# A change to a kernel

A Trainium2 kernel in raw Bass. Each change is traced through the code before it is run; then its result is given, and at the end why.

## The inputs

From the reference program:

~~~python
D_MODEL = 1024
BATCH = 1
SEQ = 256
DEPTH = 1
NORM_EPS = 1e-5
GLA_HEADS = 4
GLA_DK = 128
GLA_DV = 256
GLA_GATE_RANK = 16
GLA_TAU = 16.0
GLA_CHUNK = 64
SWA_Q_HEADS = 16
SWA_KV_HEADS = 2
SWA_GROUP = SWA_Q_HEADS // SWA_KV_HEADS
SWA_HEAD_DIM = 64
SWA_WINDOW = 128
ROPE_THETA = 10000.0
N_EXPERTS = 32
TOP_K = 4
D_FF = D_MODEL
SWIGLU_LIMIT = 7.0
SWIGLU_ALPHA = 1.702
MOE_BLOCK = 256
SPLIT_SIZES = (
    GLA_HEADS * GLA_DK,
    GLA_HEADS * GLA_DK,
    GLA_HEADS * GLA_DV,
    GLA_HEADS * GLA_DV,
    GLA_GATE_RANK,
    SWA_Q_HEADS * SWA_HEAD_DIM,
    SWA_KV_HEADS * SWA_HEAD_DIM,
    SWA_KV_HEADS * SWA_HEAD_DIM,
    D_MODEL,
    D_MODEL,
)
D_IN = sum(SPLIT_SIZES)
kernel_name = "hybrid_gla_swa_sink_moe"
_drawn_inputs = setup_inputs
def setup_inputs(seed: int = 0) -> dict:
    key = jax.random.key(seed)
    ks = jax.random.split(key, 20)
    f32 = jnp.float32
    L = DEPTH
    def nrm(k, shape, scale):
        return jax.random.normal(k, shape, f32) * scale
    return {
        "x": nrm(ks[0], (BATCH, SEQ, D_MODEL), 1.0),
        "g_mix": 1.0 + nrm(ks[1], (L, D_MODEL), 0.02),
        "w_in": nrm(ks[2], (L, D_MODEL, D_IN), D_MODEL ** -0.5),
        "b_in": nrm(ks[3], (L, D_IN), 0.02),
        "w_gla_gate": nrm(ks[4], (L, GLA_GATE_RANK, GLA_HEADS * GLA_DK), GLA_GATE_RANK ** -0.5),
        "b_gla_gate": nrm(ks[5], (L, GLA_HEADS * GLA_DK), 0.5),
        "g_gla_head": 1.0 + nrm(ks[6], (L, GLA_DV), 0.02),
        "w_gla_out": nrm(ks[7], (L, GLA_HEADS * GLA_DV, D_MODEL), (GLA_HEADS * GLA_DV) ** -0.5),
        "sinks": nrm(ks[8], (L, SWA_Q_HEADS), 1.0),
        "w_swa_out": nrm(ks[9], (L, SWA_Q_HEADS * SWA_HEAD_DIM, D_MODEL), (SWA_Q_HEADS * SWA_HEAD_DIM) ** -0.5),
        "w_out": nrm(ks[10], (L, D_MODEL, D_MODEL), D_MODEL ** -0.5),
        "g_ffn": 1.0 + nrm(ks[11], (L, D_MODEL), 0.02),
        "w_router": nrm(ks[12], (L, D_MODEL, N_EXPERTS), D_MODEL ** -0.5),
        "b_router": nrm(ks[13], (L, N_EXPERTS), 0.01),
        "w_e1": nrm(ks[14], (L, N_EXPERTS, D_MODEL, 2 * D_FF), D_MODEL ** -0.5),
        "b_e1": nrm(ks[15], (L, N_EXPERTS, 2 * D_FF), 0.01),
        "w_e2": nrm(ks[16], (L, N_EXPERTS, D_FF, D_MODEL), D_FF ** -0.5),
        "b_e2": nrm(ks[17], (L, N_EXPERTS, D_MODEL), 0.01),
        "g_final": 1.0 + nrm(ks[18], (D_MODEL,), 0.02),
    }
def setup_inputs(seed=0):
    import zlib
    import numpy as np
    out = dict(_drawn_inputs(seed))
    spreads = {}
    factors = {'g_gla_head': 3.36, 'sinks': 3.502, 'b_e1': 8.0, 'b_e2': 8.0, 'g_final': 2.907}
    for name, (base, spread) in spreads.items():
        noise = np.random.default_rng([zlib.crc32(name.encode()), seed]).standard_normal(out[name].shape)
        drawn = base * np.exp(spread * noise) if base else spread * noise
        out[name] = __import__('jax').numpy.asarray(drawn.astype(out[name].dtype))
    for name, factor in factors.items():
        out[name] = (out[name] * factor).astype(out[name].dtype)
    return out
~~~

## The kernel

This version passes the check below. Parts that the changes do not touch are left out, as marked.

~~~python
from contextlib import ExitStack
import numpy as np
import concourse.bass as bass
from concourse import mybir
ALU = mybir.AluOpType
ACT = mybir.ActivationFunctionType
F32 = mybir.dt.float32
F32R = mybir.dt.float32r
BF16 = mybir.dt.bfloat16
U32 = mybir.dt.uint32
I32 = mybir.dt.int32
AX_X = mybir.AxisListType.X
P = 128
D = 1024
SEQ = 256
TT = SEQ // P
KT = D // P
# ... lines 18 to 23 left out
QH, HD = 16, 64
KVW = 256
HALF = HD // 2
# ... lines 27 to 30 left out
NE = 32
TOPK = 4
SLOTS = 64
# ... lines 34 to 37 left out
BW = 512
NSLOT = 16
SLOTW = 2048
# ... lines 41 to 44 left out
CHW = 2 * SLOTW
NCHUNK = NSLOT // 2
# ... lines 47 to 50 left out
EXTRA = 2
HELD = NCHUNK + EXTRA
BLOCKS = ["sq0", "sq1", "skv", "gq", "gk", "gv0", "gv1", "gr0", "gr1", "ga0", "ga1", "gb0", "gb1",
          "glao0", "glao1", "swao0", "swao1", "wo0", "wo1"]
NB = len(BLOCKS)
# ... lines 56 to 62 left out
C_GMIX, C_BQ, C_BK, C_BGA, C_BGB, C_BGATE, C_GFFN, C_BLR = 0, 8, 12, 16, 24, 32, 36, 44
# ... lines 64 to 66 left out
T_ID = 0
T_ONE = T_ID + P
T_SWA = T_ONE + P
T_DIAG = T_SWA + SEQ
T_COS = T_DIAG + 32
T_SIN = T_COS + TT * HALF
T_TRI = T_SIN + TT * HALF
T_IOTA = T_TRI + P
T_THR = T_IOTA + SLOTS
T_HOT = T_THR + PASSES
NTAB = T_HOT + NE
# ... lines 78 to 96 left out
def program(nc, x, wblk, wskv, wgate, cv, rows, brow, tab, wrout, be1, be2, gfin, wexp, out):
    with ExitStack() as ctx:
        def sb(name, shape, dt=F32):
            return ctx.enter_context(nc.sbuf_tensor(name, shape, dt))
        def sem(name):
            return ctx.enter_context(nc.semaphore(name))
# ... lines 103 to 122 stand in the diff
        CV = sb("CV", [P, NCV])
        ROW = sb("ROW", [P, NROW])
        TAB = sb("TAB", [P, NTAB])
        WR = sb("WR", [P, KT, NE])
        BE1 = sb("BE1", [3 * NE, 2 * D], BF16)
        SM = sb("SM", [P, 168])
        NBI = sb("NBI", [P, 1], I32)
# ... lines 130 to 142 left out
        def small(a, n):
            return SM[:, a:a + n]
        S_SS, S_VAR, S_SD, S_RS = small(0, 2), small(2, 2), small(4, 2), small(6, 2)
        S_MX = [small(10 + 4 * b, 4) for b in range(2)]
        S_NM = [small(18 + 4 * b, 4) for b in range(2)]
        S_SUM = [small(26 + 4 * b, 4) for b in range(2)]
        S_DS = [small(34 + 4 * b, 4) for b in range(2)]
        S_ES = [small(42 + 4 * b, 4) for b in range(2)]
        S_DEN = [small(50 + 4 * b, 4) for b in range(2)]
# ... lines 152 to 158 stand in the diff
        S_RG = [small(142 + i, 1) for i in range(TT)]
        S_GT = [small(144 + 4 * i, 4) for i in range(TT)]
        S_SQ = small(158, 4)
        S_PRE = small(162, 1)
        S_CNT, S_CMP, S_NP = small(152, 1), small(153, PASSES), small(157, 1)
        IDX = [sb(f"IDX{i}", [P, 8], U32) for i in range(TT)]
        RSR, DIAG = SIG[:, 0:SEQ], SIG[:, BW:BW + SEQ]
        def feature(t):
            return t[:].rearrange("p i d -> p (i d)").rearrange("p (k t) -> p k t", k=KT)
        def slot(s, rounded=False):
            return slots_R[s][:] if rounded else ring[:, s * SLOTW:(s + 1) * SLOTW]
        HTL, HTL_R = (slot(HTL_SLOT, r).rearrange("p (k t) -> p k t", k=KT) for r in (False, True))
        qT = feature(SQ)
        HT2 = (HT_R[:], HTL_R)
        OB2 = (feature(SQ_R), feature(SQR_R))
# ... lines 174 to 188 stand in the diff
        BE2R = HTf[NE:2 * NE, 0:D].rearrange("p (g w) -> p g w", g=2)
        BE2 = BRW[0:3 * NE, :, SEQ:2 * SEQ].bitcast(BF16)
# ... lines 191 to 197 stand in the diff
        PTf = PTG[:].rearrange("p h b t -> p (h b t)")
        AT = PTf[:, 0:512]
        Y = PTf[:, 512:1024]
        SELG = PTf[:, 1024:1280].rearrange("p (i r c) -> p i r c", i=TT, r=2)
        SEL = PTf[:, 1280:1344].bitcast(BF16).rearrange("p (i c) -> p i c", i=TT)
        SELE = PTf[0:3 * NE, 1344:1376].bitcast(BF16)
        KDf = KD[:].rearrange("p i d -> p (i d)")
# ... lines 205 to 210 stand in the diff
        def bk(b, w=512, p=P):
            return PS[0:p, b, 0:w]
        x_in, ident_in, tab_in, cv_in, row_in = sem("x_in"), sem("ident_in"), sem("tab_in"), sem("cv_in"), sem("row_in")
        wg_in, wr_in, be1_in, be2_in, gfin_in = sem("wg_in"), sem("wr_in"), sem("be1_in"), sem("be2_in"), sem("gfin_in")
# ... lines 215 to 229 left out
            sem("gla_ops"), sem("gla_sc"), sem("gla_pt"), sem("gla_o"), sem("gla_sq"), sem("gla_var"), sem("gla_sd"), sem("gla_oa"))
        gla_zero = sem("gla_zero")
        gr_sig, gr_ready, gr_last = sem("gr_sig"), sem("gr_ready"), sem("gr_last")
        oat_full, oat_hi, oat_lo = sem("oat_full"), sem("oat_hi"), sem("oat_lo")
# ... lines 234 to 246 stand in the diff
        ext_in = [sem(f"ext_in{n}") for n in range(EXTRA)]
        resid_done, cnt_read = sem("resid_done"), sem("cnt_read")
        chunk_used = sem("chunk_used")
        sel_ready, xg_full, xt_ready = sem("sel_ready"), sem("xg_full"), sem("xt_ready")
# ... lines 251 to 258 stand in the diff
        qt_cp, selg_raw, lin_ready = sem("qt_cp"), sem("selg_raw"), sem("lin_ready")
        dve_step, act_step = sem("dve_step"), sem("act_step")
        block = ctx.enter_context(nc.Block())
        def w_slot(u):
            return (u - (NU - len(W_SLOTS))) % len(W_SLOTS)
        def w_unit(u, rounded=False):
            return slot(W_SLOTS[w_slot(u)], rounded)[:, 0:unit_width(u)]
        def h_unit(u, rounded=False):
# ... lines 267 to 291 left out
        def evacuated(eng, u):
            eng.wait_ge(pj_free[u % NPJ], u // NPJ + 1)
        @block.sync
        def _(sp):
            for i in range(TT):
                sp.dma_start(X[:, i, :], x[i * P:(i + 1) * P, :]).then_inc((x_in, x_in1)[i], 16)
            def bias(n):
                sp.dma_start(BRW[:, n % 2, :], brow[n:n + 1, :].partition_broadcast(P)).then_inc(bias_in[n % 2], 16)
            def first_chunk(c):
                s, dst = slot_of(c)
                if c == 0:
                    sp.wait_ge(gla_o, GH)
                    sp.wait_ge(sw_out, NGRP)
# ... lines 305 to 310 left out
                sp.dma_start(dst, wexp[c]).then_inc(slot_in[s], 16)
            early = 0
            for u in range(NU):
                if u >= len(W_SLOTS):
                    multiplied(sp, u - len(W_SLOTS))
                if BLOCKS[u // 2] == "skv":
                    sp.dma_start(w_unit(u), wskv[u % 2]).then_inc(unit_in[w_slot(u)], 16)
                else:
                    sp.dma_start(w_unit(u), wblk[u - 2 * (u >= 6)]).then_inc(unit_in[w_slot(u)], 16)
                if u == 0:
                    sp.dma_start(TAB[:, T_SWA:NTAB], tab[:, T_SWA:NTAB]).then_inc(tab_in, 16)
# ... lines 322 to 333 left out
            def load_body(turn, e0):
                for c in range(UNROLL * CH):
                    s, dst = refill(c)
                    sp.wait_ge(chunk_used, turn * (UNROLL * CH) + c - NCHUNK + 1)
                    sp.dma_start(dst, wexp[e0 * CH + c]).then_inc(slot_in[s], 16)
# ... lines 339 to 351 stand in the diff
                sp.dma_start(dst, wexp[c]).then_inc(slot_in[s], 16)
            with sp.Fori(1, NE // UNROLL) as i:
                load_body(i, i * UNROLL)
            sp.wait_ge(np_ready, 1)
            passes = sp.value_load(NBI[0:1, 0:1], min_val=1, max_val=PASSES)
            with sp.If(passes > 1):
                with sp.Fori(1, passes) as b:
                    with sp.Fori(0, NE // UNROLL) as i:
                        load_body(b * (NE // UNROLL) + i, i * UNROLL)
            for i in range(TT):
                sp.wait_ge(out_ready, i + 1)
                sp.dma_start(out[i * P:(i + 1) * P, BW:D], OUTB[:, i, BW:D]).then_inc(out_done, 16)
                if i == 0:
                    sp.wait_ge(out_a, 1)
                    sp.dma_start(out[0:P, 0:BW], OUTB[:, 0, 0:BW]).then_inc(out_done, 16)
            sp.wait_ge(out_done, 2 * 16 * TT)
        @block.gpsimd
        def _(pool):
# ... lines 370 to 372 left out
            nc.gpsimd.tensor_tensor(w_unit(0, True)[:, half:2 * half], w_unit(0)[:, half:2 * half],
                                    h_unit(0, True)[:, half:2 * half].bitcast(F32), ALU.subtract).then_inc(lo_p, 1)
            pool.dma_start(ROW[:], rows.partition_broadcast(P)).then_inc(row_in, 16)
            pool.dma_start(WG[0:RANK, :], wgate).then_inc(wg_in, 16)
            pool.dma_start(WR[:], wrout).then_inc(wr_in, 16)
            def gr_finish(u):
# ... lines 379 to 381 left out
                nc.gpsimd.tensor_tensor(part, part, SIG[:, m * BW:(m + 1) * BW], ALU.mult).then_inc(gr_half, 1)
                pool.wait_ge(gr_half, u - 13)
# ... lines 384 to 386 left out
            for u in range(NU):
                if u == 21:
                    gr_finish(16)
                if by_pool(u):
                    pool.wait_ge(hi_ready, u + 1)
                    quarter = unit_width(u) // 4
                    for n in range(4):
                        part = slice(n * quarter, (n + 1) * quarter)
                        last = nc.gpsimd.tensor_tensor(w_unit(u, True)[:, part], w_unit(u)[:, part],
                                                       h_unit(u, True)[:, part].bitcast(F32), ALU.subtract)
# ... lines 397 to 414 stand in the diff
            pe.wait_ge(ident_in, 16)
            pe.wait_ge(x_in, 16)
            pe.wait_ge(x_in1, 16)
            for a in range(4):
                for q in range(4):
                    k, i = 2 * a + q // 2, q % 2
                    last = nc.tensor.transpose(PS[:, 4 + a, q * P:(q + 1) * P], X[:, i, k * P:(k + 1) * P], ident)
# ... lines 422 to 625 left out
            def new_x_t(n):
                for i in range(TT):
                    evacuated(pe, 2 * (NB - 2 + n) + i)
                    for k in range(KH * n, KH * (n + 1)):
                        q = 2 * (k % 2) + i
                        last = nc.tensor.transpose(PS[:, 4 + k // 2, q * P:(q + 1) * P], X[:, i, k * P:(k + 1) * P], ident)
                        if i == TT - 1 and k % 2 == 1:
                            last.then_inc(xnT_full, 1)
            def logits(n):
                if n == 0:
                    pe.wait_ge(xnT_ready, 2)
                for k in range(KH * n, KH * (n + 1)):
                    if k % 2 == 0:
                        pe.wait_ge(xnT_ready, k // 2 + 1)
                    for i in range(TT):
                        last = mm(PS[:, 4 + i, 0:NE], xnT[:, k, i * P:(i + 1) * P], WR[:, k, :],
                                  start=(k == 0), stop=(k == KT - 1))
                return last
            pe.wait_ge(wr_in, 16)
            dense(NB - 1, {(0, 1): [lambda: new_x_t(0)], (1, 0): [lambda: logits(0)]})
            def residual(i, n):
                return mm(bk(2 * i + n), ident, X[:, i, n * BW:(n + 1) * BW], start=True, stop=True, skip_group_check=True)
            new_x_t(1)
# ... lines 649 to 663 stand in the diff
                        last = mm(PS[:, 7, k * SLOTS:(k + 1) * SLOTS], XP[n // TT][:, n % TT, k * P:(k + 1) * P],
                                  SEL[:, n % TT, :], start=(n == 0), stop=(n == 3 * TT - 1))
                last.then_inc(xg_full, 1)
            def scatter(i):
                for n in range(2):
                    rows = slice(n * SLOTS, (n + 1) * SLOTS)
                    last = mm(bk(2 * i + n), SELT[rows, i * P:(i + 1) * P], Y[rows, :],
                              start=False, stop=True, skip_group_check=True)
                return last
            def both_halves(b, lhsT, rhs, start, stop):
                for g in range(2):
# ... lines 675 to 683 stand in the diff
            pe.wait_ge(cnt_read, 1)
            def expert(turn, j):
                e = turn * UNROLL + j
                first = isinstance(turn, int)
                def chunk(c):
# ... lines 689 to 692 left out
                    elif first and n < HELD:
                        pe.wait_ge(ext_in[n - NCHUNK], 16)
                        data = (EXT0, EXT1)[n - NCHUNK][:]
                    else:
                        pe.wait_ge(slot_in[s], turn * 48 + 16 * ((n - EXTRA) // NCHUNK + 1))
                    return data
                pe.wait_ge(sele_ready, e + 1)
# ... lines 700 to 703 left out
                pe.wait_ge(xt_ready, e + 1)
                for c in range(CH1):
# ... lines 706 to 711 left out
                    if c == 0:
                        pe.wait_ge(y_ready, e + 1)
                        for g in range(2):
                            last = mm(PS[g * SLOTS:(g + 1) * SLOTS, 6, :], SELE, BE2[:, g, :], start=True, stop=False)
                    last.then_inc(chunk_used, 1)
                pe.wait_ge(sel_ready, e + 2)
# ... lines 718 to 723 stand in the diff
                scatter(0)
                pe.wait_ge(act_ready, e + 2)
                for q in range(4):
                    last = nc.tensor.transpose(PS[:, 4, q * P:(q + 1) * P], LIN[:, q * P:(q + 1) * P], ident)
# ... lines 728 to 752 left out
        def _(act):
            fn = nc.scalar.activation
            steps = [0]
            def link(ins):
                steps[0] += 1
                ins.then_inc(act_step, 1)
                act.wait_ge(act_step, steps[0])
            def split(u):
# ... lines 761 to 763 left out
                fn(h_unit(u, True), w_unit(u), ACT.Copy).then_inc(hi_ready, 1)
            act.dma_start(TAB[:, 0:T_SWA], tab[:, 0:T_SWA]).then_inc(ident_in, 16)
            act.dma_start(CV[:], cv).then_inc(cv_in, 16)
            def preload(func):
                fn(S_PRE, TAB[:, T_ID:T_ID + 1], func).then_inc(act_step, 1)
# ... lines 769 to 772 left out
            for i in range(TT):
                act.wait_ge((x_in, x_in1)[i], 16)
                fn(SQ[:, i, :], X[:, i, :], ACT.Square, accum_out=S_SS[:, i:i + 1]).then_inc(ssq0, 1)
            act.wait_ge(var0, 1)
            fn(S_SD, S_VAR, ACT.Sqrt).then_inc(sd0, 1)
            split(0)
            for a in range(4):
                act.wait_ge(ht_raw, 2 * (a + 1))
                fn(HT_R[:, 2 * a:2 * a + 2, :], HTL[:, 2 * a:2 * a + 2, :], ACT.Copy).then_inc(ht_hi, 1)
# ... lines 782 to 787 left out
            fn(LRT[0:RANK, :], PS[0:RANK, 3, 0:SEQ], ACT.Identity, bias=col(C_BLR, p=RANK)).then_inc(lr_ready, 1)
# ... lines 789 to 805 left out
            fn(W1, W1, ACT.Ln, bias=1.0).then_inc(gate_sp, 1)
# ... lines 807 to 809 left out
            for a in range(2):
                act.wait_ge(qt_full, a + 1)
                fn(qT[:, 2 * a:2 * a + 2, :], PS[:, 4 + a, :].rearrange("p (k t) -> p k t", k=2), ACT.Copy).then_inc(qt_cp, 1)
            split(13)
            def swa_exp(n):
# ... lines 815 to 817 left out
                for hh in range(HG):
                    fn(SS[:, q, hh, 0:ns], SS[:, q, hh, 0:ns], ACT.Exp, bias=S_NM[q][:, hh:hh + 1],
                       accum_out=S_SUM[q][:, hh:hh + 1])
                fn(S_ES[q], S_DS[q], ACT.Exp).then_inc(sw_exp, 1)
            def swa_pt(n):
                i = n // (NGRP // TT)
                act.wait_ge(sw_t, n + 1)
                fn(PTS[:, n % 2, 0:2, 0:(i + 1) * P],
                   PS[:, 6, :].rearrange("p (h s) -> p h s", h=2)[:, :, 0:(i + 1) * P], ACT.Copy).then_inc(sw_ptA, 1)
            def gr_sigmoid(u):
# ... lines 828 to 831 left out
                fn(SIG[:, m * BW:(m + 1) * BW], GR[:, m, n * BW:(n + 1) * BW], ACT.Sigmoid).then_inc(gr_sig, 1)
            def block_decays():
# ... lines 834 to 837 left out
                fn(v0[:, :, P:SEQ], b0[:, :, P:SEQ], ACT.Exp, scale=1.0 / TAU).then_inc(decay_out, 1)
                for n, w in ((2, W1), (3, W2)):
                    act.wait_ge(decay_in, n)
                    fn(w, w, ACT.Exp, scale=1.0 / TAU).then_inc(decay_out, 1)
            def near_decays():
                act.wait_ge(decay_in, 4)
                act.wait_ge(decay_out, 1)
                fn(B, TMP, ACT.Exp, scale=1.0 / TAU).then_inc(decay_out, 1)
                act.wait_ge(decay_out, 4)
                fn(TMP, TMP, ACT.Exp, scale=-1.0 / TAU).then_inc(decay_out, 1)
# ... lines 848 to 859 left out
            def high_t(dst, full, done):
                for a in range(4):
                    act.wait_ge(full, a + 1)
                    fn(dst[:, 2 * a:2 * a + 2, :], PS[:, 4 + a, :].rearrange("p (k t) -> p k t", k=2), ACT.Copy).then_inc(done, 1)
# ... lines 864 to 871 left out
            for h in range(GH):
                act.wait_ge(gla_o, h + 1)
                act.wait_ge(gla_sq, TT * h)
                for i in range(TT):
                    fn(PS[:, 3, i * GDV:(i + 1) * GDV], PS[:, 4 + h, i * GDV:(i + 1) * GDV], ACT.Square,
                       accum_out=S_GS[:, TT * h + i:TT * h + i + 1]).then_inc(gla_sq, 1)
            act.wait_ge(gla_var, 1)
            fn(S_GSD, S_GVAR, ACT.Sqrt).then_inc(gla_sd, 1)
# ... lines 880 to 887 left out
            for c in range(2):
                act.wait_ge(mix_ready, c + 1)
                fn(MIX2[0][:, 2 * c:2 * c + 2, :].rearrange("p k t -> p (k t)"), MIX[c], ACT.Copy).then_inc(mix_hi, 1)
            split(NU - 3)
            split(NU - 2)
            for c in range(2, 4):
                act.wait_ge(mix_ready, c + 1)
# ... lines 895 to 914 stand in the diff
            act.wait_ge(np_ready, 1)
            passes = act.value_load(NBI[0:1, 0:1], min_val=1, max_val=PASSES)
            with act.Fori(0, passes) as b:
                with act.Fori(0, NE) as e:
                    done = b * NE + e
                    act.wait_ge(glu_ready, done + 1)
                    fn(SGM, GLU, ACT.Sigmoid, scale=ALPHA).then_inc(sgm_ready, 1)
                    act.wait_ge(at_full, done + 1)
# ... lines 923 to 928 stand in the diff
            preload(ACT.Sqrt)
            def squares(i):
                act.wait_ge(moe_done, i + 1)
                for n in range(2):
                    fn(OUTB[:, i, n * BW:(n + 1) * BW], bk(2 * i + n), ACT.Square,
                       accum_out=S_SQ[:, 2 * i + n:2 * i + n + 1]).then_inc(ssqf, 1)
            def root(i):
                act.wait_ge(varf, i + 1)
                fn(S_SD[:, i:i + 1], S_VAR[:, i:i + 1], ACT.Sqrt).then_inc(sdf, 1)
            def first_half(i):
                act.wait_ge(rsf, i + 1)
                act.wait_ge(xg_ready, 2 * i + 1)
                fn(OUTB[:, i, 0:BW], X[:, i, 0:BW], ACT.Copy, scale=S_RS[:, i:i + 1]).then_inc(out_a, 1)
# ... lines 942 to 948 left out
            act.dma_start(out[P:2 * P, 0:BW], OUTB[:, 1, 0:BW]).then_inc(out_done, 16)
        @block.vector
        def _(dve):
            v = nc.vector
            steps = [0]
            def link(ins):
                steps[0] += 1
                ins.then_inc(dve_step, 1)
                dve.wait_ge(dve_step, steps[0])
            def mean_eps(ssq, var, n, count_sem, count, done):
                dve.wait_ge(count_sem, count)
                v.tensor_scalar(var, ssq, 1.0 / n, EPS, ALU.mult, ALU.add).then_inc(done, 1)
            def rest(u):
                dve.wait_ge(hi_ready, u + 1)
                v.tensor_tensor(w_unit(u, True), w_unit(u), h_unit(u, True).bitcast(F32), ALU.subtract).then_inc(lo_v, 1)
# ... lines 964 to 967 left out
            for i in range(TT):
                v.tensor_scalar(DIAG[:, i * P:(i + 1) * P], ident, S_RS[:, i:i + 1], None, ALU.mult).then_inc(diag_ready, 1)
# ... lines 970 to 972 left out
            for a in range(4):
# ... lines 974 to 977 left out
                if a == 1 or a == 3:
                    for n in range(a - 1, a + 1):
                        dve.wait_ge(ht_hi, n + 1)
                        v.tensor_tensor(HT2[1][:, 2 * n:2 * n + 2, :], HTL[:, 2 * n:2 * n + 2, :],
                                        HT_R[:, 2 * n:2 * n + 2, :].bitcast(F32), ALU.subtract).then_inc(ht_ready, 1)
                if a == 1:
                    half = unit_width(0) // 2
                    dve.wait_ge(hi_ready, 1)
                    v.tensor_tensor(w_unit(0, True)[:, 0:half], w_unit(0)[:, 0:half],
                                    h_unit(0, True)[:, 0:half].bitcast(F32), ALU.subtract).then_inc(lo_v, 1)
            rest(2)
            def bias_part(part, dst, raw, base, done):
                places = [dst[(base + n) % 3 * NE:((base + n) % 3 + 1) * NE] for n in range(3)]
                if part == 2:
                    v.tensor_copy(places[0], raw).then_inc(done, 1)
# ... lines 993 to 1002 left out
            def token_major(u, dst, w, done=None):
# ... lines 1004 to 1007 left out
                v.tensor_tensor(dst, bk(u % NPJ, w), BRW[:, n % 2, 0:w], ALU.add).then_inc(pj_free[u % NPJ], 1)
            cos = TAB[:, T_COS:T_COS + TT * HALF].rearrange("p (i d) -> p i d", i=TT)
            sin = TAB[:, T_SIN:T_SIN + TT * HALF].rearrange("p (i d) -> p i d", i=TT)
            def rotate(src, dst, n, i, done):
# ... lines 1012 to 1024 left out
                last.then_inc(done, 1)
                dve.wait_ge(done, i + 1)
# ... lines 1027 to 1031 left out
            dve.wait_ge(tab_in, 16)
# ... lines 1033 to 1160 left out
            def rest_t(pair, full, done):
                dve.wait_ge(full, 4)
                for a in range(4):
                    hi = pair[0][:, 2 * a:2 * a + 2, :].bitcast(F32)
# ... lines 1165 to 1168 left out
                    v.tensor_tensor(pair[1][:, 2 * a:2 * a + 2, :], PS[:, 4 + a, :].rearrange("p (k t) -> p k t", k=2), hi,
                                    ALU.subtract).then_inc(done, 1)
# ... lines 1171 to 1208 left out
            for i in (13, 14):
                for half in range(2):
# ... lines 1211 to 1213 left out
                    v.tensor_tensor(MIX[c], bk(u % NPJ), MIX[c], ALU.mult).then_inc(pj_free[u % NPJ], 1)
# ... lines 1215 to 1218 left out
            def mix_rest(c):
                dve.wait_ge(mix_hi, c + 1)
                v.tensor_tensor(MIX2[1][:, 2 * c:2 * c + 2, :].rearrange("p k t -> p (k t)"), MIX[c],
                                MIX2[0][:, 2 * c:2 * c + 2, :].bitcast(F32).rearrange("p k t -> p (k t)"),
                                ALU.subtract).then_inc(mix_lo, 1)
            for i in (15, 16):
                for half in range(2):
# ... lines 1226 to 1228 left out
                    v.tensor_tensor(GB[c], bk(u % NPJ), GB[c], ALU.mult).then_inc(pj_free[u % NPJ], 1)
                    evacuated(dve, u)
                    v.tensor_tensor(MIX[c], MIX[c], GB[c], ALU.add).then_inc(mix_ready, 1)
# ... lines 1232 to 1238 left out
            v.memset(SELT[0:SLOTS, :], 0.0).then_inc(selT_a, 1)
            v.memset(SELT[SLOTS:P, :], 0.0).then_inc(selT_b, 1)
            gffn = col(C_GFFN, KT)
            for i in (17, 18):
                for m in range(TT):
# ... lines 1244 to 1246 left out
                    v.tensor_tensor(xs, bk(u % NPJ), xs, ALU.add).then_inc(pj_free[u % NPJ], 1)
                if i == 18:
                    dve.wait_ge(ssq1, 2 * TT)
                    link(v.tensor_reduce(S_SS, S_SQ.rearrange("p (i n) -> p i n", i=TT), AX_X, ALU.add))
                    v.tensor_scalar(S_VAR, S_SS, 1.0 / D, EPS, ALU.mult, ALU.add).then_inc(var1, 1)
                for a in range(2 * (i - 17), 2 * (i - 16)):
                    dve.wait_ge(xnT_full, a + 1)
                    v.tensor_tensor(xnT[:, 2 * a:2 * a + 2, :], PS[:, 4 + a, :].rearrange("p (k t) -> p k t", k=2),
# ... lines 1255 to 1291 stand in the diff
                return a.broadcast_to([P, a.shape[1], SLOTS])
            def spread2(a):
                return a.unsqueeze(3).broadcast_to([P, TT, 2, SLOTS])
            def hot(a):
# ... lines 1296 to 1303 stand in the diff
            link(last)
            v.tensor_reduce(S_CNT, PS[:, 4, 2 * NE:3 * NE], AX_X, ALU.max).then_inc(cnt_read, 1)
            dve.wait_ge(cnt_read, 1)
# ... lines 1307 to 1315 stand in the diff
            link(last)
            for i in range(TT):
                last = v.tensor_scalar(S_GT[i], S_EG[i], S_RG[i], None, ALU.mult)
            link(last)
# ... lines 1320 to 1327 stand in the diff
            with dve.Fori(0, passes) as b:
                with dve.Fori(0, NE) as e:
                    done = b * NE + e
                    dve.wait_ge(chunk_used, done * CH + 1)
                    v.tensor_tensor(SEL, iota, spread(RK[:, :, bass.ds(done + 1, 1)]), ALU.is_equal).then_inc(sel_ready, 1)
                    v.tensor_tensor(SELG, iota2, spread2(RK[:, :, bass.ds(done, 1)]), ALU.is_equal).then_inc(selg_raw, 1)
                    v.tensor_copy(SELE, hot(bass.ds(T_HOT + (e + 1) % NE, 1))).then_inc(sele_ready, 1)
                    dve.wait_ge(selg_raw, done + 1)
                    v.tensor_tensor(SELG, SELG, spread2(GT_[:, :, bass.ds(e, 1)]), ALU.mult).then_inc(selg_ready, 1)
                    dve.wait_ge(chunk_used, done * CH + CH1)
                    dve.wait_ge(act_ready, done + 1)
                    v.tensor_scalar(GLU, bk(4), LIMIT, None, ALU.min).then_inc(glu_ready, 1)
                    v.tensor_scalar(LIN, bk(5), -LIMIT, LIMIT, ALU.max, ALU.min).then_inc(u_read, 1)
                    dve.wait_ge(glu_ready, done + 1)
                    dve.wait_ge(u_read, done + 1)
                    v.scalar_tensor_tensor(LIN, LIN, 1.0, GLU, ALU.add, ALU.mult).then_inc(lin_ready, 1)
# ... lines 1344 to 1351 stand in the diff
            dve.wait_ge(gfin_in, 16)
            for i in range(TT):
                dve.wait_ge(moe_done, i + 1)
                for n in range(2):
                    dve.wait_ge(ssqf, 2 * i + max(n, i) + 1)
# ... lines 1357 to 1363 stand in the diff
                dve.wait_ge(rsf, i + 1)
                dve.wait_ge(xg_ready, 2 * i + 2)
                v.tensor_scalar(OUTB[:, i, BW:D], X[:, i, BW:D], S_RS[:, i:i + 1], None, ALU.mult).then_inc(out_ready, 1)
def kernel(**inputs):
# ... lines 1368 to 1431 left out
~~~

## The check

Each version is built for the chip and then run in the instruction-level simulator with its race detector on. The run must end, and the outputs must be finite and agree with the reference within bounds. A version can fail by a data race, a semaphore race, a deadlock, NaN or inf, wrong values, a read of memory that it has not written, or a refusal by the build. The simulator fills memory that was never written with NaN and refuses most reads of bytes that still belong to an earlier tile.

## Change 1, to the kernel above

~~~diff
--- before.py
+++ after.py
@@ -103,20 +103,25 @@
         shapes = {"HT": [P, KT, SEQ], "GV": [P, TT, D], "GR": [P, TT, D], "SQ": [P, TT, D], "SQR": [P, TT, D]}
         with ExitStack() as rounded:
             slots_R = [rounded.enter_context(nc.sbuf_tensor(f"slot{n}_R", [P, SLOTW], F32R)) for n in range(NSLOT)]
-            HT_R, GV_R, GR_R, SQ_R, SQR_R = [
-                rounded.enter_context(nc.sbuf_tensor(name + "_R", shape, F32R)) for name, shape in shapes.items()]
+            HT_R, GV_R, GR_R = [
+                rounded.enter_context(nc.sbuf_tensor(name + "_R", shapes[name], F32R)) for name in ("HT", "GV", "GR")]
+            rounded.enter_context(nc.sbuf_tensor("not_rounded", [P, 3 * D], F32R))
+            SQ_R, SQR_R = [
+                rounded.enter_context(nc.sbuf_tensor(name + "_R", shapes[name], F32R)) for name in ("SQ", "SQR")]
         ring = sb("ring", [P, NSLOT * SLOTW])
         EXT0 = sb("EXT0", [P, CHW])
         HT = EXT0[:, 0:SLOTW].rearrange("p (k t) -> p k t", k=KT)
         GV = EXT0[:, SLOTW:CHW].rearrange("p (i d) -> p i d", i=TT)
-        GR = sb("GR", shapes["GR"])
+        GRX = sb("GRX", [P, 5 * D])
+        GR = GRX[:, 0:2 * D].rearrange("p (i d) -> p i d", i=TT)
+        EXT1 = GRX[:, D:5 * D]
+        X = GRX[:, 2 * D:4 * D].rearrange("p (i d) -> p i d", i=TT)
+        KVRAW = GRX[:, 4 * D:4 * D + TT * KVW].rearrange("p (i d) -> p i d", i=TT)
+        KD = GRX[:, 4 * D + TT * KVW:5 * D].rearrange("p (i d) -> p i d", i=TT)
         SQ = sb("SQ", shapes["SQ"])
         SQR = sb("SQR", shapes["SQR"])
-        EXT1 = sb("EXT1", [P, CHW])
-        X = EXT1[:, 0:SLOTW].rearrange("p (i d) -> p i d", i=TT)
-        SIG = EXT1[:, SLOTW:SLOTW + D]
-        KVRAW = EXT1[:, SLOTW + D:SLOTW + D + TT * KVW].rearrange("p (i d) -> p i d", i=TT)
-        KD = EXT1[:, CHW - TT * 4 * HD:CHW].rearrange("p (i d) -> p i d", i=TT)
+        SIG = sb("SIG", [P, D])
+        TRIB = sb("TRIB", [P, 2, P], BF16)
         KTT = sb("KTT", [P, 2, SEQ])
         PTG = sb("PTG", [P, GH, 3, P])
         BRW = sb("BRW", [P, 2, BW])
@@ -152,7 +157,8 @@
         S_RD = [small(58 + 4 * b, 4) for b in range(2)]
         S_GS, S_GVAR, S_GSD, S_GRS = small(66, 8), small(74, 8), small(82, 8), small(90, 8)
         S_V8 = [small(98 + 8 * i, 8) for i in range(TT)]
-        S_IF = [small(114 + 8 * i, 8) for i in range(TT)]
+        S_RP = SM[:, 114:118].bitcast(BF16).rearrange("p (i n) -> p i n", i=TT)
+        S_RE = small(120, 2)
         S_NV = [small(130 + i, 1) for i in range(TT)]
         S_EG = [small(132 + 4 * i, 4) for i in range(TT)]
         S_ES4 = [small(140 + i, 1) for i in range(TT)]
@@ -174,15 +180,16 @@
         OA2 = (feature(GV_R), feature(GR_R))
         MIX2 = OA2
         HTf = HT[:].rearrange("p k t -> p (k t)")
-        xn = GV
         xnT = HT
         GRf = GR[:].rearrange("p i d -> p (i d)")
         RK = GRf[:, 0:TT * 129].rearrange("p (i e) -> p i e", i=TT)
         GT_ = GRf[:, 264:264 + TT * NE].rearrange("p (i e) -> p i e", i=TT)
         LG = GRf[:, 328:328 + TT * NE].rearrange("p (i e) -> p i e", i=TT)
-        MK = GRf[:, 392:392 + TT * NE].rearrange("p (i e) -> p i e", i=TT)
+        MK = GRf[:, 392:392 + TT * NE // 2].bitcast(BF16).rearrange("p (i e) -> p i e", i=TT)
         OH = GRf[:, 456:456 + TT * TOPK * NE].rearrange("p (i k e) -> p i k e", i=TT, k=TOPK)
         BIG = GRf[:, 712:712 + TT * NE].rearrange("p (i e) -> p i e", i=TT)
+        GF = GRX[:, 4 * D:5 * D]
+        RSP = TAB[:, T_SWA:T_SWA + TT * 3 * P // 2].bitcast(BF16).rearrange("p (i n m) -> p i n m", i=TT, n=3)
         KVf = KVRAW[:].rearrange("p i d -> p (i d)")
         OG = OH
         BE1R = HTf[0:NE, :]
@@ -191,7 +198,7 @@
         SQRf = SQR[:].rearrange("p i d -> p (i d)")
         SQf = SQ[:].rearrange("p i d -> p (i d)")
         XP = [a.bitcast(BF16).rearrange("p (i d) -> p i d", i=TT)
-              for a in (SQRf[:, 0:D], SQRf[:, D:2 * D], GRf[:, D:2 * D])]
+              for a in (SQRf[:, 0:D], SQRf[:, D:2 * D], SIG[:])]
         REST = SQf.rearrange("p (i d) -> p i d", i=TT)
         XT = SQf[:, 0:512].rearrange("p (k c) -> p k c", k=KT)
         GLU, LIN, SGM = SQf[:, 512:1024], SQf[:, 1024:1536], SQf[:, 1536:2048]
@@ -205,6 +212,7 @@
         KTf = KTT[:].rearrange("p g t -> p (g t)")
         MIX = [SIG[:, 0:BW], SIG[:, BW:D], KVf, KDf]
         GB = [PTf[:, 0:BW], PTf[:, BW:D], PTf[:, D:D + BW], KTf]
+        GRS = KTf.rearrange("p (k c) -> p k c", k=KT)
         SELT = BRW[:, 0, 0:SEQ]
         OUTB = GV
         PS = ctx.enter_context(nc.psum_tensor("PS", [P, 8, 512], F32))
@@ -234,13 +242,13 @@
         obt_full, obt_hi, obt_lo = sem("obt_full"), sem("obt_hi"), sem("obt_lo")
         sw_s, sw_masked, sw_max, sw_exp = sem("sw_s"), sem("sw_masked"), sem("sw_max"), sem("sw_exp")
         sw_t, sw_ptA, sw_ptV, sw_o, sw_out = sem("sw_t"), sem("sw_ptA"), sem("sw_ptV"), sem("sw_o"), sem("sw_out")
-        x_in1, lg_read = sem("x_in1"), sem("lg_read")
+        x_in1 = sem("x_in1")
         rsf, xg_ready, out_a = sem("rsf"), sem("xg_ready"), sem("out_a")
-        ht_lo_p, gr_half, be2_ready, ssqh, rp1, rp2 = (
-            sem("ht_lo_p"), sem("gr_half"), sem("be2_ready"), sem("ssqh"), sem("rp1"), sem("rp2"))
+        gr_half, be2_ready, tri_ready = sem("gr_half"), sem("be2_ready"), sem("tri_ready")
+        rsp_in, rsp_ready, rsb_full, grs_ready = sem("rsp_in"), sem("rsp_ready"), sem("rsb_full"), sem("grs_ready")
         mix_ready, mix_hi, mix_lo = sem("mix_ready"), sem("mix_hi"), sem("mix_lo")
-        ssq1, var1, sd1, xn_ready, xnT_full, xnT_ready, lg_full = (
-            sem("ssq1"), sem("var1"), sem("sd1"), sem("xn_ready"), sem("xnT_full"), sem("xnT_ready"), sem("lg_full"))
+        ssq1, var1, sd1, xnT_full, xnT_ready, lg_full = (
+            sem("ssq1"), sem("var1"), sem("sd1"), sem("xnT_full"), sem("xnT_ready"), sem("lg_full"))
         top_ready, eg_ready, mask_ready, rank_full, gat_ready, gatT_full, gatT_ready, np_ready = (
             sem("top_ready"), sem("eg_ready"), sem("mask_ready"), sem("rank_full"), sem("gat_ready"), sem("gatT_full"), sem("gatT_ready"), sem("np_ready"))
         slot_in = [sem(f"slot_in{s}") for s in range(NCHUNK)]
@@ -251,8 +259,8 @@
         u_read, glu_ready, sgm_ready, act_ready = sem("u_read"), sem("glu_ready"), sem("sgm_ready"), sem("act_ready")
         y_ready, at_full, at_ready = sem("y_ready"), sem("at_full"), sem("at_ready")
         selg_ready, selT_full, selT_a, selT_b = sem("selg_ready"), sem("selT_full"), sem("selT_a"), sem("selT_b")
-        sele_ready, xp1, rest1, xp2, xp3, be1_ready = (
-            sem("sele_ready"), sem("xp1"), sem("rest1"), sem("xp2"), sem("xp3"), sem("be1_ready"))
+        sele_ready, be1_ready = sem("sele_ready"), sem("be1_ready")
+        xp1, rest1, xp2, xp3 = sem("xp1"), sem("rest1"), sem("xp2"), sem("xp3")
         moe_done, xf_ready, ssqf, varf, sdf, out_ready, out_done = (
             sem("moe_done"), sem("xf_ready"), sem("ssqf"), sem("varf"), sem("sdf"), sem("out_ready"), sem("out_done"))
         scattered = sem("scattered")
@@ -339,13 +347,11 @@
             for c in range(EARLY, NCHUNK):
                 first_chunk(c)
             sp.wait_ge(lg_full, 1)
-            sp.wait_ge(xp1, 2)
-            sp.wait_ge(rest1, 1)
-            sp.wait_ge(rp1, 1)
             sp.dma_start(EXT0[:], wexp[NCHUNK]).then_inc(ext_in[0], 16)
             sp.wait_ge(resid_done, 1)
             sp.wait_ge(ssq1, 2 * TT)
-            sp.dma_start(EXT1[:], wexp[NCHUNK + 1]).then_inc(ext_in[1], 16)
+            sp.wait_ge(xp3, 2 * TT)
+            sp.dma_start(EXT1, wexp[NCHUNK + 1]).then_inc(ext_in[1], 16)
             for c in range(HELD, UNROLL * CH):
                 s, dst = refill(c)
                 sp.wait_ge(chunk_used, c - (HELD if c < HELD + NCHUNK else NCHUNK) + 1)
@@ -397,18 +403,25 @@
                     last.then_inc(lo_p, 1)
                 if u == 17:
                     pool.wait_ge(row_in, 16)
+                    pool.wait_ge(tab_in, 16)
+                    nc.gpsimd.tensor_copy(TRIB[:, 0, :], TAB[:, T_TRI:T_TRI + P]).then_inc(tri_ready, 1)
+                    nc.gpsimd.memset(TRIB[:, 1, :], 1.0).then_inc(tri_ready, 1)
                 if u in (19, 20):
                     gr_finish(u - 5)
                 if u == 27:
                     multiplied(pool, GATES_DONE - 1)
                     pool.dma_start(BE1R, be1).then_inc(be1_in, 16)
                     pool.dma_start(BE2R, be2.rearrange("e (g w) -> e g w", g=2)).then_inc(be2_in, 16)
-            pool.wait_ge(xp1, 1)
-            nc.gpsimd.tensor_tensor(REST[:, 1, :], xn[:, 1, :], XP[0][:, 1, :], ALU.subtract).then_inc(rp1, 1)
-            pool.wait_ge(xp2, 1)
-            nc.gpsimd.tensor_tensor(XP[2][:, 1, :], REST[:, 1, :], XP[1][:, 1, :], ALU.subtract).then_inc(rp2, 1)
+            for q in range(2 * TT):
+                x_part = X[:, q % 2, q // 2 * BW:(q // 2 + 1) * BW]
+                hi, mid, lo = (xp[:, q % 2, q // 2 * BW:(q // 2 + 1) * BW] for xp in XP)
+                left = REST[:, q % 2, q // 2 * BW:(q // 2 + 1) * BW]
+                pool.wait_ge(xp1, q + 1)
+                nc.gpsimd.tensor_tensor(left, x_part, hi, ALU.subtract).then_inc(rest1, 1)
+                pool.wait_ge(xp2, q + 1)
+                nc.gpsimd.tensor_tensor(lo, left, mid, ALU.subtract).then_inc(xp3, 1)
             pool.wait_ge(chunk_used, HELD)
-            pool.dma_start(SIG[:], gfin.partition_broadcast(P)).then_inc(gfin_in, 16)
+            pool.dma_start(GF, gfin.partition_broadcast(P)).then_inc(gfin_in, 16)
         @block.tensor
         def _(pe):
             mm = nc.tensor.matmul
@@ -649,15 +662,21 @@
             residual(0, 0)
             logits(1).then_inc(lg_full, 1)
             residual(1, 0)
-            tri, ones = TAB[:, T_TRI:T_TRI + P], TAB[:, T_ONE:T_ONE + P]
+            residual(0, 1)
+            residual(1, 1).then_inc(resid_done, 1)
+            tri, ones = TRIB[:, 0, :], TRIB[:, 1, :]
+            pe.wait_ge(tri_ready, 2)
             pe.wait_ge(mask_ready, 1)
             mm(PS[:, 4, 0:NE], tri, MK[:, 0, :], start=True, stop=True)
             mm(PS[:, 4, NE:2 * NE], tri, MK[:, 1, :], start=True, stop=False)
             mm(PS[:, 4, NE:2 * NE], ones, MK[:, 0, :], start=False, stop=True)
             mm(PS[:, 4, 2 * NE:3 * NE], ones, MK[:, 0, :], start=True, stop=False)
             mm(PS[:, 4, 2 * NE:3 * NE], ones, MK[:, 1, :], start=False, stop=True).then_inc(rank_full, 1)
-            residual(0, 1)
-            residual(1, 1).then_inc(resid_done, 1)
+            def gather_scale():
+                for n in range(3 * TT):
+                    last = mm(PS[:, 5, SEQ:SEQ + SLOTS], RSP[:, n % TT, n // TT, :], SEL[:, n % TT, :],
+                              start=(n == 0), stop=(n == 3 * TT - 1))
+                last.then_inc(rsb_full, 1)
             def gather():
                 for k in range(KT):
                     for n in range(3 * TT):
@@ -675,9 +694,11 @@
                     last = mm(PS[g * SLOTS:(g + 1) * SLOTS, b, :], lhsT, rhs[:, g * 512:(g + 1) * 512],
                               start=start, stop=stop)
                 return last
-            pe.wait_ge(xp3, 1)
-            pe.wait_ge(rp2, 1)
+            pe.wait_ge(rsp_ready, 1)
             pe.wait_ge(sel_ready, 1)
+            gather_scale()
+            pe.wait_ge(xp2, 2 * TT)
+            pe.wait_ge(xp3, 2 * TT)
             gather()
             pe.wait_ge(be1_ready, 1)
             pe.wait_ge(be2_ready, 1)
@@ -718,6 +739,7 @@
                 gather()
                 pe.wait_ge(selg_ready, e + 1)
                 pe.wait_ge(u_read, e + 1)
+                gather_scale()
                 for i in range(TT):
                     last = nc.tensor.transpose(PS[:, 5, i * P:(i + 1) * P], SELG[:, i], ident)
                 last.then_inc(selT_full, 1)
@@ -895,20 +917,30 @@
                 fn(MIX2[0][:, 2 * c:2 * c + 2, :].rearrange("p k t -> p (k t)"), MIX[c], ACT.Copy).then_inc(mix_hi, 1)
             split(NU - 1)
             preload(ACT.Sqrt)
-            for u in range(2 * NB - 4, 2 * NB):
-                n, i = (u - 2 * NB + 4) // 2, u % 2
-                evacuated(act, u)
-                fn(SQ[:, i, n * BW:(n + 1) * BW], X[:, i, n * BW:(n + 1) * BW], ACT.Square,
-                   accum_out=S_SQ[:, 2 * i + n:2 * i + n + 1]).then_inc(ssq1, 1)
+            def x_part(t, q):
+                return t[:, q % 2, q // 2 * BW:(q // 2 + 1) * BW]
+            def square(q):
+                evacuated(act, 2 * NB - 4 + q)
+                n, i = q // 2, q % 2
+                fn(x_part(SQ, q), x_part(X, q), ACT.Square, accum_out=S_SQ[:, 2 * i + n:2 * i + n + 1]).then_inc(ssq1, 1)
+            def high(q):
+                fn(x_part(XP[0], q), x_part(X, q), ACT.Copy).then_inc(xp1, 1)
+            def middle(q):
+                act.wait_ge(rest1, q + 1)
+                fn(x_part(XP[1], q), x_part(REST, q), ACT.Copy).then_inc(xp2, 1)
+            for q in range(2 * TT):
+                square(q)
+                if q < 3:
+                    act.wait_ge(ssq1, q + 1)
+                    high(q)
+                    middle(q)
             act.wait_ge(var1, 1)
             fn(S_SD, S_VAR, ACT.Sqrt).then_inc(sd1, 1)
-            for n, i in enumerate((1, 0)):
-                act.wait_ge(xn_ready, n + 1)
-                fn(XP[0][:, i, :], xn[:, i, :], ACT.Copy).then_inc(xp1, 1)
-            act.wait_ge(rp1, 1)
-            fn(XP[1][:, 1, :], REST[:, 1, :], ACT.Copy).then_inc(xp2, 1)
-            act.wait_ge(rest1, 1)
-            fn(XP[1][:, 0, :], REST[:, 0, :], ACT.Copy).then_inc(xp2, 1)
+            act.wait_ge(ssq1, 2 * TT)
+            high(2 * TT - 1)
+            middle(2 * TT - 1)
+            act.wait_ge(rsp_in, 1)
+            fn(RSP, S_RP[:, :, 0:3].unsqueeze(3).broadcast_to([P, TT, 3, P]), ACT.Copy).then_inc(rsp_ready, 1)
             for i in range(TT):
                 act.wait_ge(top_ready, i + 1)
                 fn(S_EG[i], S_V8[i][:, 0:TOPK], ACT.Exp, bias=S_NV[i], accum_out=S_ES4[i]).then_inc(eg_ready, 1)
@@ -923,6 +955,7 @@
                     fn(AT, bk(4), ACT.Copy).then_inc(at_ready, 1)
                     act.wait_ge(selT_full, done + 1)
                     act.wait_ge(scattered, done + 1)
+                    act.wait_ge(grs_ready, done + 2)
                     fn(SELT[0:SLOTS, :], PS[0:SLOTS, 5, 0:SEQ], ACT.Copy).then_inc(selT_a, 1)
                     act.wait_ge(chunk_used, done * CH + CH)
                     fn(Y, bk(6), ACT.Copy).then_inc(y_ready, 1)
@@ -1255,37 +1288,37 @@
                                     gffn[:, 2 * a:2 * a + 2].unsqueeze(2).broadcast_to([P, 2, SEQ]), ALU.mult).then_inc(xnT_ready, 1)
             dve.wait_ge(sd1, 1)
             link(v.reciprocal(S_RS, S_SD))
-            def norm(i):
-                v.tensor_scalar(xn[:, i, :], X[:, i, :], S_RS[:, i:i + 1], None, ALU.mult).then_inc(xn_ready, 1)
-            norm(1)
+            rs, left = (a.unsqueeze(2) for a in (S_RS, S_RE))
+            link(v.tensor_copy(S_RP[:, :, 0:1], rs))
+            link(v.tensor_tensor(left, rs, S_RP[:, :, 0:1], ALU.subtract))
+            link(v.tensor_copy(S_RP[:, :, 1:2], left))
+            v.tensor_tensor(S_RP[:, :, 2:3], left, S_RP[:, :, 1:2], ALU.subtract).then_inc(rsp_in, 1)
             dve.wait_ge(lg_full, 1)
             for i in range(TT):
                 last = v.scalar_tensor_tensor(LG[:, i, :], PS[:, 4 + i, 0:NE], S_RS[:, i:i + 1],
                                               ROW[:, R_ROUTER:R_ROUTER + NE], ALU.mult, ALU.add)
-            last.then_inc(lg_read, 1)
-            norm(0)
-            dve.wait_ge(lg_read, 1)
+            link(last)
             for i in range(TT):
                 last = v.max(S_V8[i], LG[:, i, :])
             link(last)
             for i in range(TT):
-                v.tensor_scalar(S_NV[i], S_V8[i][:, 0:1], -1.0, None, ALU.mult).then_inc(top_ready, 1)
                 last = v.max_index(IDX[i][:], S_V8[i], LG[:, i, :])
             link(last)
+            top = [P, TT, TOPK, NE]
+            experts = TAB[:, T_IOTA:T_IOTA + NE].unsqueeze(1).broadcast_to([P, TOPK, NE])
             for i in range(TT):
-                last = v.tensor_copy(S_IF[i], IDX[i][:])
+                last = v.tensor_tensor(OH[:, i], experts, IDX[i][:, 0:TOPK].unsqueeze(2).broadcast_to([P, TOPK, NE]),
+                                       ALU.is_equal)
             link(last)
-            top = [P, TT, TOPK, NE]
-            experts = TAB[:, T_IOTA:T_IOTA + NE].unsqueeze(1).unsqueeze(1).broadcast_to(top)
-            indices = SM[:, 114:114 + 8 * TT].rearrange("p (i k) -> p i k", i=TT)[:, :, 0:TOPK]
-            link(v.tensor_tensor(OH, experts, indices.unsqueeze(3).broadcast_to(top), ALU.is_equal))
-            v.tensor_reduce(MK, OH.rearrange("p i k e -> p i e k"), AX_X, ALU.add).then_inc(mask_ready, 1)
-            dve.wait_ge(xp1, 2)
-            v.tensor_tensor(REST[:, 0, :], xn[:, 0, :], XP[0][:, 0, :], ALU.subtract).then_inc(rest1, 1)
+            v.tensor_reduce(MK, OH.rearrange("p i k e -> p i e k"), AX_X, ALU.max).then_inc(mask_ready, 1)
+            for i in range(TT):
+                v.tensor_scalar(S_NV[i], S_V8[i][:, 0:1], -1.0, None, ALU.mult).then_inc(top_ready, 1)
             dve.wait_ge(mask_ready, 1)
             link(v.tensor_scalar(BIG, MK, -1e6, 1e6, ALU.mult, ALU.add))
             dve.wait_ge(rank_full, 1)
             link(v.tensor_tensor(RK[:, :, 0:NE], BIG, PS[:, 4, 0:TT * NE].rearrange("p (i e) -> p i e", i=TT), ALU.add))
+            x_bank = PS[:, 7, :].rearrange("p (k c) -> p k c", k=KT)
+            scale_bank = PS[:, 5, SEQ:SEQ + SLOTS].unsqueeze(1).broadcast_to([P, KT, SLOTS])
             iota = TAB[:, T_IOTA:T_IOTA + SLOTS].unsqueeze(1).broadcast_to([P, TT, SLOTS])
             iota2 = TAB[:, T_IOTA:T_IOTA + SLOTS].unsqueeze(1).unsqueeze(1).broadcast_to([P, TT, 2, SLOTS])
             def spread(a):
@@ -1296,8 +1329,11 @@
                 return TAB[0:3 * NE, a].broadcast_to([3 * NE, SLOTS])
             v.tensor_tensor(SEL, iota, spread(RK[:, :, 0:1]), ALU.is_equal).then_inc(sel_ready, 1)
             v.tensor_copy(SELE, hot(slice(T_HOT, T_HOT + 1))).then_inc(sele_ready, 1)
-            dve.wait_ge(xp2, 2)
-            v.tensor_tensor(XP[2][:, 0, :], REST[:, 0, :], XP[1][:, 0, :], ALU.subtract).then_inc(xp3, 1)
+            dve.wait_ge(rsb_full, 1)
+            v.tensor_tensor(GRS, scale_bank, spread(gffn.unsqueeze(2)), ALU.mult).then_inc(grs_ready, 1)
+            dve.wait_ge(grs_ready, 1)
+            dve.wait_ge(xg_full, 1)
+            v.tensor_tensor(XT, x_bank, GRS, ALU.mult).then_inc(xt_ready, 1)
             v.memset(RK[:, :, PASSES * NE:PASSES * NE + 1], 1e6)
             for b in range(1, PASSES):
                 last = v.tensor_scalar(RK[:, :, b * NE:(b + 1) * NE], RK[:, :, 0:NE], float(-b * SLOTS), None, ALU.add)
@@ -1307,9 +1343,6 @@
             link(v.tensor_scalar(S_CMP, TAB[:, T_THR:T_THR + PASSES], S_CNT, None, ALU.is_lt))
             link(v.tensor_reduce(S_NP, S_CMP, AX_X, ALU.add))
             v.tensor_copy(NBI[:], S_NP).then_inc(np_ready, 1)
-            x_bank = PS[:, 7, :].rearrange("p (k c) -> p k c", k=KT)
-            dve.wait_ge(xg_full, 1)
-            v.tensor_tensor(XT, x_bank, spread(gffn.unsqueeze(2)), ALU.mult).then_inc(xt_ready, 1)
             dve.wait_ge(eg_ready, TT)
             for i in range(TT):
                 last = v.reciprocal(S_RG[i], S_ES4[i])
@@ -1320,8 +1353,7 @@
             gates = SM[:, 144:144 + 4 * TT].rearrange("p (i k) -> p i k", i=TT)
             link(v.tensor_tensor(OG, OH, gates.unsqueeze(3).broadcast_to(top), ALU.mult))
             link(v.tensor_reduce(GT_, OG.rearrange("p i k e -> p i e k"), AX_X, ALU.add))
-            dve.wait_ge(xp3, 1)
-            dve.wait_ge(rp2, 1)
+            dve.wait_ge(xp3, 2 * TT)
             v.memset(LIN, 0.0).then_inc(act_ready, 1)
             dve.wait_ge(np_ready, 1)
             passes = dve.value_load(NBI[0:1, 0:1], min_val=1, max_val=PASSES)
@@ -1344,8 +1376,12 @@
                     dve.wait_ge(lin_ready, done + 1)
                     dve.wait_ge(sgm_ready, done + 1)
                     v.tensor_tensor(LIN, LIN, SGM, ALU.mult).then_inc(act_ready, 1)
+                    dve.wait_ge(rsb_full, done + 2)
+                    dve.wait_ge(selT_full, done + 1)
+                    v.tensor_tensor(GRS, scale_bank, spread(gffn.unsqueeze(2)), ALU.mult).then_inc(grs_ready, 1)
+                    dve.wait_ge(grs_ready, done + 2)
                     dve.wait_ge(xg_full, done + 2)
-                    v.tensor_tensor(XT, x_bank, spread(gffn.unsqueeze(2)), ALU.mult).then_inc(xt_ready, 1)
+                    v.tensor_tensor(XT, x_bank, GRS, ALU.mult).then_inc(xt_ready, 1)
                     dve.wait_ge(selT_full, done + 1)
                     dve.wait_ge(scattered, done + 1)
                     v.tensor_copy(SELT[SLOTS:P, :], PS[SLOTS:P, 5, 0:SEQ]).then_inc(selT_b, 1)
@@ -1357,7 +1393,7 @@
                     if n == 1 - i:
                         link(v.tensor_tensor(S_SS[:, i:i + 1], S_SQ[:, 2 * i:2 * i + 1], S_SQ[:, 2 * i + 1:2 * i + 2], ALU.add))
                         v.tensor_scalar(S_VAR[:, i:i + 1], S_SS[:, i:i + 1], 1.0 / D, EPS, ALU.mult, ALU.add).then_inc(varf, 1)
-                    v.tensor_tensor(X[:, i, n * BW:(n + 1) * BW], bk(2 * i + n), SIG[:, n * BW:(n + 1) * BW],
+                    v.tensor_tensor(X[:, i, n * BW:(n + 1) * BW], bk(2 * i + n), GF[:, n * BW:(n + 1) * BW],
                                     ALU.mult).then_inc(xg_ready, 1)
                 dve.wait_ge(sdf, i + 1)
                 v.reciprocal(S_RS[:, i:i + 1], S_SD[:, i:i + 1]).then_inc(rsf, 1)
~~~

### Trace

1. Diff in order.
- Layout: GR, EXT1, X, KVRAW and KD become views of GRX [P,5*D]. SIG and TRIB become tensors. A pad of 3*D enters the rounded stack.
- Views: S_RP, S_RE, bf16 MK, GF, RSP (over TAB), GRS (over KTT) and XP[2] on SIG.
- Semaphores: six names go, five come.
- SP: EXT0 keeps only `lg_full`; EXT1 gains `xp3`.
- Pool: fills TRIB, computes four rest/low quarters, loads gfin into GF.
- PE: residuals move ahead of the rank matmuls, which become bf16; `gather_scale` writes bank 5, columns 256:320.
- ACT: squares interleave with high/middle copies; RSP broadcast; a `grs_ready` wait.
- DVE: splits S_RS, changes the one-hot code, computes GRS, multiplies XT by GRS; the tail reads GF.

2. Do the rounded aliases still line up? Rounded order is 16 slots, HT 2048, GV 2048, GR 2048, pad 3072, SQ, SQR. Plain order is ring, EXT0 4096, GRX 5120, SQ, SQR. GR_R takes GRX 0:2048, the pad 2048:5120, and SQ_R meets SQ. EXT1 is 1024:5120, exactly CHW = 4096. X is 2048:4096, KVRAW 4096:4608, KD 4608:5120. The views agree.

3. Space. GR plus EXT1 was 6144 words; GRX plus SIG is 6144. TRIB adds 512 bytes. NCV and NROW are left out, so a total cannot be formed. Printed sizes (ring 131072, EXT0 16384, GRX and SIG 24576, SQ and SQR 16384, KTT 2048, PTG 6144, BRW 4096, BE1 4096, WR 1024, SM 672, TAB about 3600, TRIB 512) reach about 210.6 thousand bytes, against roughly 212,992 by the Trainium skill's SBUF page. This stays a small open risk.

4. Does the EXT1 load overwrite live data? It covers GR's upper half, X, KVRAW and KD. PE reads X in the transposes and four residuals; `resid_done` is on the last. MIX2[1] in GR_R is read by earlier wo matmuls, and the TensorE page says matmuls complete in program order. ACT's X reads end with high(3), pool's with the fourth `left`. `sp.wait_ge(xp3, 2 * TT)` follows both. RK, GT_, OH and BIG end at GRf 776, below 1024. EXT0 no longer holds xn, and its xnT reader is covered by `lg_full`.

5. XP quarters. q=0: ACT squares SQ part 0, waits ssq1 1, copies high, xp1=1. Pool writes REST part 0 over that square, rest1=1; ACT copies middle, xp2=1; pool writes low into SIG, xp3=1. q=2 uses row 0, columns 512:1024. q=3: the square runs first, then DVE makes var1, ACT the root, then high and middle. Is there a cycle? DVE waits ssq1 4 after evacuating units 36 and 37; pool needs, among others, ACT's earlier splits. None appears. SIG's old MIX data has been split before wo matmuls can yield evacuated unit 34.

6. XT overlays REST. DVE writes it after `xg_full`, and PE's first gather waits xp2 4 and xp3 4. The LIN memset also waits xp3 4. Both overlays close.

7. RSP takes 2*3*128/2 = 384 words from T_SWA. SWA 256, DIAG 32, COS 64 and SIN 64 end at +416, where TRI begins. TRI, IOTA, THR and HOT survive. S_RP is eight bf16 values as [2,4]; elements 0, 1, 2 are written with links before `rsp_in`, and ACT reads 0:3 only. The three parts sum to the fp32 scale closely.

8. TRIB: pool waits tab_in 16, copies TRI, memsets ones; PE waits tri_ready 2. MK is written by a max reduce over 0/1 values to bf16, exact and not an accumulating low-precision add. IDX uint32 enters `is_equal` directly; the VectorE page says integer operands are converted to fp32, and indices below 32 are exact.

9. Residuals moved earlier: banks 0 to 3. `new_x_t(1)` waits for evacuation of units 36 and 37, and DVE evacuates in order, so the projection banks are free and X is complete.

10. First gather_scale: may bank 5 still be read as logits? `sel_ready` follows the LG read on DVE. PE writes 256:320 with n=0..5, parts (n//2) and rows (n%2), giving rs of the chosen token on all partitions. Could expert 0's bias matmuls overwrite bank 5 before GRS reads it, since the SELT memsets already satisfy selT 1? DVE places GRS and its self-wait before S_CNT, whose `cnt_read` PE awaits before any expert. Closed. The gather producing `xg_full` precedes that wait, so DVE's XT does not block cnt_read.

11. Loop trip done=0: PE runs gather, waits u_read 1, then gather_scale gives rsb_full=2, clearing bank 5 bits only after GLU/LIN reads. Transposes fill 0:256, selT_full=1. DVE waits rsb_full 2 and selT_full 1, so PE has left bank 5 when GRS is read. ACT waits grs_ready 2 before reading bank 5; the SELT halves then use different quadrants, legal by the PSUM page. Middle trip done=15 needs rsb_full 17, grs_ready 17. Last trip of a first pass, done=31, needs 33; initial 1 plus 32 gives 33.

12. Cycle check in that trip: DVE incremented act_ready before waiting rsb_full, and PE's gather_scale needs only sel_ready, selg_ready and u_read, all earlier on DVE. PE's LIN transposes can proceed. ACT holds selT_a until GRS, which needs nothing from ACT's later instructions. GRS overwrite: xt_ready e+1 precedes PE's gather_scale, hence rsb_full, so the old XT read is finished. The next bank 5 bias write has its exact wait in left-out lines; selT_b follows GRS on DVE and selT_a follows grs_ready, so either SELT wait now covers GRS too.

13. SEL rewrite waits chunk_used of the next expert's first chunk, after gather_scale on PE. GF: pool waits chunk_used 10, past EXT1's use as chunk 9, then fills 4096:5120; final X writes use 2048:4096. KTT's last older use, GB[3], is read by DVE before mix_ready.

14. Values: gathered raw X times rs times gffn equals the former normalised gather. The riskiest new access is the read of `scale_bank` in bank 5 beside PE and ACT, closed by cnt_read at first and by selT_full plus grs_ready in the loop. The residue is the unformed space sum and the uint32 operand. A pass is forecast.

Verdict before the run: it passes the check (chance of passing: 84 in 100).

### Result

The version passed the check. It also gave the right result on a Trainium2 chip.

## Why change 1 passed

A near version failed with a data race:

~~~text
PsumBankConflict: PSUM bank conflict (core 0): DVE READ(PS) and the earlier PE WRITE(PS) both use PSUM bank 5, partitions 0-31, and nothing orders them: the earlier instruction is PE instruction #1879 and engine DVE is only synchronized with PE instructions through #1877.
Prior Instruction I-2946 :  PE Matmult out=[dt.float32@PS_set+2688:[[4096, 128], [1, 128]]] in=[dt.float32@TAB_set:[[900, 128], [1, 128]], dt.float32@PTG_set+1152:[[1536, 128], [1, 128]]] start_tensor_calc=True stop_tensor_calc=True is_transpose=True tile_size=(128, 128) tile_position=(0, 0)  update:S[selT_full]++1
[cut]
~~~

From that version to this one:

~~~diff
--- before.py
+++ after.py
@@ -956,4 +956,5 @@
                     act.wait_ge(selT_full, done + 1)
                     act.wait_ge(scattered, done + 1)
+                    act.wait_ge(grs_ready, done + 2)
                     fn(SELT[0:SLOTS, :], PS[0:SLOTS, 5, 0:SEQ], ACT.Copy).then_inc(selT_a, 1)
                     act.wait_ge(chunk_used, done * CH + CH)
@@ -1377,4 +1378,5 @@
                     v.tensor_tensor(LIN, LIN, SGM, ALU.mult).then_inc(act_ready, 1)
                     dve.wait_ge(rsb_full, done + 2)
+                    dve.wait_ge(selT_full, done + 1)
                     v.tensor_tensor(GRS, scale_bank, spread(gffn.unsqueeze(2)), ALU.mult).then_inc(grs_ready, 1)
                     dve.wait_ge(grs_ready, done + 2)
~~~

The easiest place to break is the new `scale_bank` read in the loop. It lies in PSUM bank 5, columns 256:320, and PE's next instructions after `gather_scale()` are two transposes into columns 0:256 of the same bank. `dve.wait_ge(rsb_full, done + 2)` covers only `gather_scale`. `dve.wait_ge(selT_full, done + 1)` holds the DVE read until the second transpose has completed.

The near version lacked that wait. Its message names a DVE read and a PE transpose, #1879, updating `selT_full`, with DVE synchronized only through #1877. Those numbers fit the last `gather_scale` matmul followed by two transposes. Offset 2688 is 5 × 512 + 128, the transpose with `i` = 1. The columns are disjoint, but the Trainium skill's PSUM page makes bank × quadrant the unit, and two engines there collide.

The other added line, `act.wait_ge(grs_ready, done + 2)`, keeps ACT's read of `PS[0:SLOTS, 5, 0:SEQ]` off the DVE read, which covers all partitions. The page counts read against read too. The printed part of the message does not report that pair, and no run that omits this line alone is shown. After it, DVE copies `PS[SLOTS:P, 5, 0:SEQ]` while ACT takes the lower 64 partitions: different quadrants.

For the first GRS, DVE issues `cnt_read` later, and PE waits for it before any expert.

The trace in hindsight. Steps 10 to 12 decided it, step 11 above all: it put `selT_full` before the DVE read and `grs_ready` before ACT's. Step 9 is false in one detail: only `residual(0, 1)` and `residual(1, 1)` moved, and they write banks 1 and 3; the residuals of banks 0 and 2 stand where they stood. Its conclusion holds. The printed sum in step 3 recounts to 210,608 bytes with TAB at 900 words, the row length in the message. The pass settles that step's space doubt and the uint32 operand of step 8. Step 3 rested on NCV and NROW, left out; step 5's remark on pool and "ACT's earlier splits", and the bank 5 bias write in step 12, rested on left-out lines.

To carry over. When a new read is put in free columns of a PSUM bank already in use, follow every other engine's accesses to that bank × quadrant, reads included. Check that the reader waits for the last PE write issued there before PE is held, not just for the matmul that made its data.
